# A change to a kernel

A Trainium2 kernel in raw Bass. Each change is traced through the code before it is run; then its result is given, and at the end why.

## The inputs

From the reference program:

~~~python
D_MODEL = 1024
BATCH = 1
SEQ = 256
DEPTH = 1
N_MEM = 256
EPS = 1e-6
NEG = -1e30
A_HEADS = 16
A_HEAD_DIM = 64
A_WIDTH = A_HEADS * A_HEAD_DIM
MOBA_BLOCK = 256
MOBA_TOPK = 3
MOBA_Q_CHUNK = 32
ROPE_THETA = 10000.0
B_HEADS = 8
B_KEY_DIM = 128
B_VAL_DIM = D_MODEL // B_HEADS
B_KEY_WIDTH = B_HEADS * B_KEY_DIM
B_VAL_WIDTH = B_HEADS * B_VAL_DIM
HGRN_CHUNK = 64
X_HEADS = 4
X_HEAD_DIM = D_MODEL // X_HEADS
FFN_HIDDEN = ((8 * D_MODEL + 3 * 256 - 1) // (3 * 256)) * 256
IN_WIDTHS = (A_WIDTH, A_WIDTH, A_WIDTH, B_KEY_WIDTH, B_KEY_WIDTH, B_VAL_WIDTH, B_VAL_WIDTH, D_MODEL, D_MODEL)
IN_WIDTH = A_WIDTH * 3 + B_KEY_WIDTH * 2 + B_VAL_WIDTH * 2 + D_MODEL * 2
DEPTH_2 = 2
CTX_LEN = 256
GRID_W = 64
N_MIXERS = 2
N_LAYERS_A = (DEPTH_2 + 1) // 2
N_LAYERS_B = DEPTH_2 // 2
BRANCH_WIDTH = D_MODEL
DA_HEAD_DIM = 64
DA_HEADS = BRANCH_WIDTH // (2 * DA_HEAD_DIM)
DA_QK_WIDTH = DA_HEADS * 2 * DA_HEAD_DIM
DA_IN_WIDTH = 2 * DA_QK_WIDTH + 2 * BRANCH_WIDTH
def setup_inputs(seed=0):
    out = dict(first_inputs(seed))
    for name, value in second_inputs(seed + 1).items():
        if name != "x":
            out[name + "_2"] = value
    return out
def setup_inputs(seed=0):
    import zlib
    import numpy as np
    out = dict(_drawn_inputs(seed))
    spreads = {}
    factors = {'norm_mix_g': 5.298,
     'hgrn_lb_logits': 2.695,
     'hgrn_norm_g': 7.691,
     'norm_x_g': 8.0,
     'norm_mem_g': 8.0,
     'norm_ffn_g': 3.948,
     'final_norm_g': 2.808,
     'ada_b_2': 2.678,
     'post_g_2': 2.721,
     'a_subln_g_2': 3.35,
     'b_qk_g_2': 8.0}
    for name, (base, spread) in spreads.items():
        noise = np.random.default_rng([zlib.crc32(name.encode()), seed]).standard_normal(out[name].shape)
        drawn = base * np.exp(spread * noise) if base else spread * noise
        out[name] = __import__('jax').numpy.asarray(drawn.astype(out[name].dtype))
    for name, factor in factors.items():
        out[name] = (out[name] * factor).astype(out[name].dtype)
    return out
~~~

## The kernel

This version passes the check below. Parts that the changes do not touch are left out, as marked.

~~~python
import math
from contextlib import ExitStack
import numpy as np
import concourse.bass as bass
from concourse import mybir
F32 = mybir.dt.float32
F32R = mybir.dt.float32r
I32 = mybir.dt.int32
U32 = mybir.dt.uint32
ALU = mybir.AluOpType
ACT = mybir.ActivationFunctionType
AX_X = mybir.AxisListType.X
P = 128
T = 256
D = 1024
DT = D // P
EPS = 1e-6
NEG = -1e30
FFN = 2816
FT = FFN // P
A_HEADS, A_HD = 16, 64
B_HEADS = 8
X_HEADS, X_HD = 4, 256
DA_HEADS, DA_HD = 8, 64
GQ_HEADS, GQ_KV, GQ_HD = 8, 2, 128
LAM_INIT = 0.8 - 0.6 * math.exp(-0.3 * 0)
ADA_TILES = 48
ADA_GROUPS = 3
LEVELS = 7
TWO_PI = 2 * math.pi
PI_A = 6.28125
PI_B = float(np.float32(int((TWO_PI - PI_A) * 2 ** 20) / 2 ** 20))
PI_C = TWO_PI - PI_A - PI_B
ROUND = 1.5 * 2 ** 23
PI_F = 3.1415925
COLS = {}
# ... lines 37 to 42 left out
NCOLS = _at
RAW, HL, LOOK = 7, 4, 3
NLIN = 3
def program(nc, dram, out_dram):
    ctx = ExitStack()
    with ctx:
        base = 16512
        SLAB = DT * T * 4
        at = [base]
        def place(name, shape, dt=F32, offset=None):
            n = int(np.prod(shape[1:])) * 4
            if offset is None:
                offset = at[0]
                at[0] += (n + 31) // 32 * 32
            return nc.alloc_sbuf_tensor_at(name, shape, dt, offset=offset)
# ... lines 58 to 60 left out
        slab0 = at[0]
        at[0] += 14 * SLAB
        def slab(name, i, shape, dt=F32, extra=0):
            return place(name, [P] + shape, dt, slab0 + i * SLAB + extra)
        probs = place("probs", [P, 4, 512])
        probsT = place("probsT", [P, 2, 512])
# ... lines 67 to 72 left out
        mhalf = place("mhalf", [P, 1])
        ident = place("ident", [P, P])
        ones = place("ones", [P, P])
        causal = place("causal", [P, 2 * P])
# ... lines 77 to 84 left out
        lamt = place("lamt", [P, 6])
        coef = place("coef", [P, 4, 8])
        assert at[0] <= 229368, at[0]
        xT = slab("xT", 0, [DT, T])
        XH, XL = slab("XH", 1, [DT, T], F32R), slab("XL", 2, [DT, T], F32R)
        Q, K = slab("Q", 3, [DT, T]), slab("K", 4, [DT, T])
        V = slab("V", 5, [2, D])
        qb, fb, og = slab("qb", 6, [DT, T]), slab("fb", 7, [DT, T]), slab("og", 9, [DT, T])
        ib = slab("ib", 8, [2, D])
        ga, gb = slab("ga", 10, [DT, T]), slab("gb", 11, [DT, T])
        AH, AL = slab("AH", 12, [DT, T], F32R), slab("AL", 13, [DT, T], F32R)
        memT = slab("memT", 0, [DT, T])
        MH, ML = slab("MH", 1, [DT, T], F32R), slab("ML", 2, [DT, T], F32R)
        kh = slab("kh", 3, [DT, T])
        decF, decB = slab("decF", 4, [4, T]), slab("decB", 4, [4, T], F32, SLAB // 2)
        qk = [slab("qk0", 5, [2, 4, T]), slab("qk1", 12, [2, 4, T])]
        KX, VX = slab("KX", 13, [DT, T]), slab("VX", 0, [2, D])
        HH, HLo = slab("HH", 7, [DT, T], F32R), slab("HLo", 8, [DT, T], F32R)
        GH, GL = slab("GH", 1, [DT, T], F32R), slab("GL", 2, [DT, T], F32R)
        hres = slab("hres", 3, [DT, T])
        NH, NL = slab("NH", 5, [DT, T], F32R), slab("NL", 6, [DT, T], F32R)
        QX = slab("QX", 7, [DT, T])
        CH, CL = slab("CH", 8, [DT, T], F32R), slab("CL", 9, [DT, T], F32R)
        FH, FL = slab("FH", 7, [FT, T], F32R), slab("FL", 10, [FT, T], F32R)
        X2, XC = slab("X2", 0, [DT, T]), slab("XC", 1, [DT, T])
        WH, WL = slab("WH", 12, [2, DT, T], F32R), slab("WL", 3, [2, DT, T], F32R)
        silu_c = slab("silu_c", 2, [DT, 32])
        adaT = slab("adaT", 0, [512])
        wideT = [slab("wideT0", 2, [4, 512]), slab("wideT1", 5, [4, 512])]
        Q2, K2 = slab("Q2", 10, [DT, 2 * T]), slab("K2", 8, [DT, 2 * T])
        V2 = slab("V2", 6, [4, D])
        ZH, ZL = slab("ZH", 8, [DT, 2 * T], F32R), slab("ZL", 6, [DT, 2 * T], F32R)
        Y2 = slab("Y2", 12, [DT, 2 * T])
        QB = slab("QB", 10, [DT, T])
        KB = slab("KB", 11, [GQ_KV, 2 * T])
        VB = slab("VB", 11, [4, GQ_KV * GQ_HD], F32, SLAB // 2)
        BH, BL = slab("BH", 8, [DT, T], F32R), slab("BL", 9, [DT, T], F32R)
        YB = slab("YB", 12, [DT, T])
        W3H, W3L = slab("W3H", 6, [2, DT, T], F32R), slab("W3L", 3, [2, DT, T], F32R)
        def psum(name):
            return ctx.enter_context(nc.psum_tensor(name, [P, 512], F32))
        lin = [psum(f"lin{i}") for i in range(NLIN)]
        sc_bank = [psum("score0"), psum("score1")]
        pt_bank, o_bank, sum_bank = psum("pt_bank"), psum("o_bank"), psum("sum_bank")
        da_banks = [sc_bank[0], sc_bank[1], lin[1], lin[2]]
        ada_bank = [sc_bank[0], sc_bank[1], pt_bank]
        hg_banks = [(sc_bank[0], sc_bank[1]), (pt_bank, o_bank)]
        def sem(name):
            return ctx.enter_context(nc.semaphore(name))
        w_landed = [sem(f"w_landed{i}") for i in range(RAW)]
        w_hi_ready, w_lo_ready = sem("w_hi_ready"), sem("w_lo_ready")
        w_used = sem("w_used")
        c_in, c_ready = sem("c_in"), sem("c_ready")
        ada_used, ada_out, ada_turned, ada_ready = (sem(n) for n in ("ada_used", "ada_out", "ada_turned", "ada_ready"))
        lin_out = [sem(f"lin_out{i}") for i in range(NLIN)]
        cols_in = sem("cols_in")
# ... lines 141 to 164 left out
        def col(name, i=0):
            return cols[:, COLS[name][0] + i:COLS[name][0] + i + 1]
        def colr(name):
            a, n = COLS[name]
            return cols[:, a:a + n]
# ... lines 170 to 179 left out
        def evac_pending():
            while pending:
                steps.append(("evac", pending.pop(0)))
        def lin_step(stage, t, kts, feat, op, width, evac, kind="split", part=None):
            pieces = []
            for tt in ([t] if feat else [t, t + 1]):
                k = 0
                while k < kts and part != 1:
                    n = min(DT, kts - k)
                    tile = {"stage": stage, "t": tt, "k": k, "n": n, "kind": kind, "i": len(tiles)}
                    tile["s"] = n_split[0]
                    n_split[0] += 1
                    tiles.append(tile)
                    pieces.append(tile)
                    k += n
            g = n_lin[0]
            n_lin[0] += 1
            stage_last[stage] = g
            slot = len(rot_uses)
            if evac[0] == "silu":
                rot_uses.append(("lin", g + 1))
                n_gate[0] += 1
            elif evac[0] == "zgate":
                n_z[0] += 1
                rot_uses.append(("z", n_z[0]))
            if part == 0:
                n_half[0] += 1
            pos = n_split[0]
            s = {"g": g, "pieces": pieces, "feat": feat, "op": op, "w": width, "evac": evac, "part": part,
                 "t": t, "stage": stage, "pos": pos, "kind": kind, "kts": kts, "half": n_half[0],
                 "slot": slot, "z": n_z[0], "gate": n_gate[0], "first_slot": None if feat or kind != "split" else (pos - 2) % HL}
            assert feat or (pos % 2 == 0)
            if evac[0] == "qk3":
                s["sq"] = new_sq(evac[3], 0, None, width // P, 1)
                lin_sq[0] = s["sq"]
            s["later"] = defer[0]
            steps.append(("lin", s))
            lin_of[stage, t] = g
            if defer[0]:
                pending.append(s)
        def operand(H, L, wide=False, ops=None):
            return {"H": H, "L": L, "wide": wide, "ops": ops}
        def new_norm(n_in, W):
            n = n_norm[0]
            n_norm[0] += 1
            return {"n": n, "inv": 1.0 / n_in, "w": W}
        def new_sq(N, k, src, tts, K):
            m = n_sq[0]
            n_sq[0] += 1
            N["m"] = n_sq[0]
            return {"N": N, "k": k, "src": src, "tts": tts, "K": K, "m": m}
        def sq_step(N, k, src, K=DT, after=None, kind="sq"):
            s = new_sq(N, k, src, N["w"] // P, K)
            s["after"] = after
            s["pos"] = n_split[0]
            if kind == "sq":
                steps.append(("sq", s))
                return
            if k:
                steps.append(("sqmm", N["late"]))
            N["late"] = s
            steps.append(("sqa", s))
        def rt_step(N):
            if "late" in N:
                steps.append(("sqmm", N["late"]))
            steps.append(("rt", {"N": N, "n": N["n"], "tts": N["w"] // P}))
        def bc_step(N):
            N["r"] = n_bc[0]
            n_bc[0] += 1
            steps.append(("bc", {"N": N, "n": N["n"], "r": N["r"], "tts": N["w"] // P, "w": N["w"]}))
        def bc_with(N):
            lin_s = steps[-1][1]
            bc_step(N)
            lin_s["bc"] = steps.pop()[1]
        def gain_step(k, src, gain, H, L, after=None):
            n_op[0] += 1
            n_hi[0] += 1
            steps.append(("gain", {"k": k, "src": src, "gain": gain, "H": H, "L": L, "after": after, "op": n_op[0],
                                   "hi": n_hi[0], "pos": n_split[0]}))
        def shift_step(N, layer, st, src, H, L):
            first = n_op[0]
            n_op[0] += DT
            n_hi[0] += DT
            steps.append(("shift", {"N": N, "layer": layer, "st": st, "src": src, "H": H, "L": L, "op0": first,
                                    "hi0": n_hi[0] - DT, "u0": n_u[0], "pos": n_split[0]}))
            n_u[0] += DT
        def post_step(N, layer, st, y, res, k):
            n_res[0] += 1
            steps.append(("post", {"N": N, "layer": layer, "st": st, "y": y, "res": res, "k": k, "res_n": n_res[0]}))
            return n_res[0]
# ... lines 270 to 275 left out
        def rope_step(dst, halves, cos, sin, after_g=None, after_res=None):
            steps.append(("rope", {"r": n_rope[0], "dst": dst, "half": halves, "cos": cos, "sin": sin,
                                   "after_g": after_g, "after_res": after_res, "slot": len(rot_uses)}))
            n_rope[0] += 1
            rot_uses.append(("rope", n_rope[0]))
        ada_at = [0]
        def ada_some(k):
            for _ in range(k):
                g, kt = divmod(ada_at[0], DT)
                if g == ADA_GROUPS:
                    return
                ada_at[0] += 1
                pair = []
                for half in range(2):
                    n = 2 * DT * g + 2 * kt + half
                    tile = {"stage": "ada", "t": n, "k": 0, "n": DT, "kind": "ada", "i": len(tiles), "a": n}
                    tiles.append(tile)
                    pair.append(tile)
                steps.append(("adamm", {"g": g, "k": kt, "pair": pair, "stream": pair[1]["i"] + 1}))
                if kt == DT - 1:
                    steps.append(("adaout", {"g": g}))
        def ada_turn(g):
            steps.append(("adaturn", {"g": g}))
        def attention(new_units, fill):
# ... lines 300 to 338 left out
        NX = new_norm(D, T)
# ... lines 340 to 345 left out
        XW = operand(XH, XL, ops=ops)
        def feat8(stage, op, evac, width=T, kts=DT, fill=None):
            for t in range(8):
                lin_step(stage, t, kts, True, op, width, evac)
                if fill:
                    fill(t)
# ... lines 352 to 390 left out
        def fill_w():
            for _ in range(3):
                if todo:
                    n, t, ev, feat = todo.pop(0)
                    lin_step(n, t, DT, feat, XW, T, ev)
                    if n == "og_b" and t == 7:
                        steps.append(("gates", {"g": n_lin[0] - 1, "sig": [fb], "silu": [qb, og]}))
        attention([head_a(h) for h in range(A_HEADS)], fill_w)
# ... lines 399 to 403 left out
        NM = new_norm(D, T)
# ... lines 405 to 414 left out
        MW = operand(MH, ML, ops=ops)
        kv = [("k_x", t, ("R", KX, NM), True) for t in range(8)] + [("v_x", t, ("tok", VX, t, NM), False) for t in range(0, 8, 2)]
        ROUNDS = LEVELS + 2
        def hform(i):
            steps.append(("hform", {"grp": i // ROUNDS, "r": i % ROUNDS, "i": i}))
        def hg_norm(pr):
            N = new_norm(P, 512)
            sq_step(N, 0, qb[:, 2 * pr:2 * pr + 2, :], 1, ("hg", 2 * (pr // 2) + 2))
            hg_norms.append(N)
            rt_step(N)
# ... lines 425 to 427 left out
        for i in range(2 * ROUNDS):
# ... lines 429 to 432 left out
            if kv:
                n, t, ev, feat = kv.pop(0)
                lin_step(n, t, DT, feat, MW, T, ev)
                if n == "k_x" and t == 0:
                    bc_with(NM)
            if i % ROUNDS == ROUNDS - 1:
# ... lines 439 to 456 left out
        def residual(stage, op, kts, gain, H, L, beside=None, ada_each=0):
            N = new_norm(D, T)
            ops = []
            for t in range(8):
                ada_some(ada_each)
                lin_step(stage, t, kts, True, op, T, ("add", hres))
                if t == 0 and beside:
                    beside()
                sq_step(N, t, hres[:, t, :], DT, ("g", lin_of[stage, t]), "late")
                if gain:
                    gain_step(t, hres[:, t, :], gain, H[:, t, :], L[:, t, :], ("g", n_lin[0] - 1))
                    ops.append(n_op[0])
            rt_step(N)
            return N, operand(H, L, ops=ops) if gain else None
# ... lines 471 to 473 left out
        def q_x():
            lin_step("q_x", q_todo.pop(0), DT, True, op3, T, ("R", QX, N3))
        q_x()
        bc_with(N3)
        for _ in range(3):
            q_x()
        def head_x(h):
            u = {"segs": [(0, 256, None), (256, 256, None)], "scale": X_HD ** -0.5, "rt": None, "need_q": 2 * h + 1,
                 "mm": [(s * 256, 256, QX[:, 2 * h + k, s * 128:s * 128 + 128], KX[:, 2 * h + k, :], k == 0, k == 1)
                        for s in range(2) for k in range(2)]}
            pv = []
            for dv in range(2):
                for kt in range(2):
                    pv.append((dv * 256, 256, VX[:, kt, h * 256 + dv * 128:h * 256 + dv * 128 + 128],
                               (kt * 256, 256), kt == 0, kt == 1))
            return {"units": [u], "blocks": [(0, 0), (128, 256), (256, 128), (384, 384)], "out": (0, 128), "pv": pv,
                    "copies": [(slice(0, 512), probsT, slice(0, 512))], "first": True, "last": True,
                    "evac": ("split", [(CH[:, 2 * h + dv, :], CL[:, 2 * h + dv, :], slice(dv * 256, dv * 256 + 256))
                                       for dv in range(2)])}
        def fill_x():
            if q_todo:
                q_x()
                q_x()
        attention([head_x(h) for h in range(X_HEADS)], fill_x)
        N4, op4 = residual("wo_x", operand(CH, CL), DT, "norm_ffn", NH, NL)
        steps.append(("silu_c", {}))
        NP = [new_norm(D, T), new_norm(D, T)]
        for t in range(FT):
            if 2 <= t < 2 + 2 * DT:
                ada_some(1)
            if t == 2 + DT + 1:
                ada_turn(0)
            elif t == 2 + 2 * DT + 1:
                ada_turn(1)
            lin_step("gate", t, DT, True, op4, T, ("silu", None, N4))
            if t == 0:
                bc_with(N4)
            lin_step("up", t, DT, True, op4, T, ("up", None, N4))
            if 4 <= t < 4 + DT:
                sq_step(NP[1], t - 4, XC[:, t - 4, :], DT, "ctx", "late")
            elif t == 4 + DT:
                rt_step(NP[1])
        ops_c = []
        def ctx_norm():
            bc_step(NP[1])
            shift_step(NP[1], 0, 1, XC, WH, WL)
            ops_c.extend(n_op[0] - DT + k + 1 for k in range(DT))
        N5, _ = residual("ffn_out", operand(FH, FL), FT, None, None, None, ctx_norm, ada_each=1)
        ada_turn(2)
        bc_step(N5)
        for k in range(DT):
            n_res[0] += 1
            steps.append(("final", {"N": N5, "k": k, "res_n": n_res[0]}))
            sq_step(NP[0], k, X2[:, k, :], DT, ("res", n_res[0]))
        rt_step(NP[0])
        bc_step(NP[0])
        shift_step(NP[0], 0, 0, X2, WH, WL)
        ops2 = [n_op[0] - DT + k + 1 for k in range(DT)]
        W2 = operand(WH, WL, True, ops2)
        for t in range(8):
            lin_step("q_2", t, DT, True, W2, 2 * T, ("act", Q2))
            if t:
                rope_step(Q2[:, t - 1, 0:T], 32, tab2[:, 0, :], tab2[:, 1, :], n_lin[0] - 2)
        for t in range(8):
            lin_step("k_2", t, DT, True, W2, 2 * T, ("act", K2))
            rope_step(K2[:, t - 1, 0:T] if t else Q2[:, 7, 0:T], 32, tab2[:, 0, :], tab2[:, 1, :], n_lin[0] - 2)
        for t in range(0, 8, 2):
            for part in range(2):
                lin_step("v_2", t, DT, False, W2, 2 * T, ("tok", V2, t, None), "split", part)
            if t == 0:
                rope_step(K2[:, 7, 0:T], 32, tab2[:, 0, :], tab2[:, 1, :], n_lin[0] - 3)
        roped_2 = n_rope[0]
        assert ada_at[0] == DT * ADA_GROUPS
        combo_da, unit_da = len(combos), len(units)
        def head_da(h):
            made = []
            vh = [V2[:, i, h * 128:h * 128 + 128] for i in range(4)]
            for part in range(3):
                us = []
                for s in range(2):
                    qq = Q2[64 * s:64 * s + 64, h, :]
                    kk_ = K2[64 * s:64 * s + 64, h, :]
                    if part < 2:
                        segs = [(0, 512, None)]
                        mm = [(0, 512, qq[:, part * 128:part * 128 + 128], kk_, True, True)]
                    else:
                        segs = [(0, 256, None), (256, 256, None)]
                        mm = [(i * 256, 256, qq[:, 256 + i * 128:384 + i * 128], kk_[:, 256:512], True, True)
                              for i in range(2)]
# ... lines 563 to 575 left out
                made.append({"units": us, "blocks": blocks, "out": (0, 128), "pv": pv, "copies": copies, "head": h,
                             "first": True, "last": True, "evac": ("copy", Q2[:, h, :], 512)})
            return made
        heads_before = len(groups)
        sub = []
        fills = [0]
        def sub_norm(h):
            N = new_norm(P, 512)
            sub.append(N)
            sq_step(N, 0, Q2[:, h, :], 1, ("heads", heads_before + h + 1), "late")
        def sub_apply(h):
            bc_step(sub[h])
            n_res[0] += 1
            steps.append(("headn", {"N": sub[h], "dst": Q2[:, h, :], "gain": ("subln", 0), "res_n": n_res[0],
                                    "heads": heads_before + h + 1}))
        def fill_da():
            h, part = divmod(fills[0], 3)
            fills[0] += 1
            if part == 0 and h >= 2:
                sub_apply(h - 2)
            elif part == 1 and h >= 1:
                sub_norm(h - 1)
            elif part == 2 and h >= 1:
                rt_step(sub[h - 1])
        attention([c for h in range(DA_HEADS) for c in head_da(h)], fill_da)
# ... lines 601 to 607 left out
        NY = new_norm(D, 2 * T)
# ... lines 609 to 612 left out
        NQ = [new_norm(D, T), new_norm(D, T)]
        ops3 = []
        def add_y(st, ks):
            res = XC if st else X2
            for k in ks:
                r = post_step(NY, 0, st, Y2[:, k, st * T:(st + 1) * T], res, k)
                sq_step(NQ[st], k, res[:, k, :], DT, ("res", r))
            if ks[-1] == DT - 1:
                rt_step(NQ[st])
        def norm_q(st):
            bc_step(NQ[st])
            shift_step(NQ[st], 1, st, XC if st else X2, W3H, W3L)
            ops3.append([n_op[0] - DT + k + 1 for k in range(DT)])
# ... lines 626 to 632 left out
        def finish(late):
            if late is None:
                return
            steps.append(("sqmm", late["sq"]))
            rt_step(late["N"])
            if late["t"] is not None:
                rope_step(QB[:, late["t"], :], 64, tab2[:, 2, :], tab2[:, 3, :], late["g"])
        def q_tile(t):
            lin_step("q_3", t, DT, True, W3x, T, ("qk3", QB, ("qk_g", 0), q_norms[t]))
            finish(late)
            return {"sq": lin_sq[0], "N": q_norms[t], "g": n_lin[0] - 1, "t": t}
# ... lines 644 to 685 left out
        NZ = new_norm(D, T)
# ... lines 687 to 712 left out
        def after_lin(eng, g):
            for b in range(NLIN):
                uses = len(range(b, g + 1, NLIN))
                if uses:
                    eng.wait_ge(lin_out[b], uses)
        def lin_done(eng, s):
            if s["part"] == 0:
                eng.wait_ge(half_done, s["half"])
            else:
                eng.wait_ge(w_used, s["pos"])
# ... lines 723 to 737 left out
        def half_views(i):
            grp, r = divmod(i, ROUNDS)
            half = 1 << (r - 1)
            cutv = lambda a: a.rearrange("p h (b c) -> p (h b) c", c=2 * half)
            hs = slice(4 * grp, 4 * grp + 4)
            return half, cutv(decF[:, :, :]), cutv(decB[:, :, :]), cutv(qb[:, hs, :]), cutv(kh[:, hs, :]), \
                cutv(qk[i % 2][:, 0, :, :]), cutv(qk[i % 2][:, 1, :, :])
        def key_rounds(i):
            return sum(1 for j in range(i) if j % ROUNDS >= 2)
        def landed(eng, tile):
            eng.wait_ge(w_landed[tile["i"] % RAW], 16 * (tile["i"] // RAW + 1))
        def rot_free(eng, slot):
            if slot >= 2:
                kind, n = rot_uses[slot - 2]
                if kind == "rope":
                    eng.wait_ge(roped, n)
                elif kind == "z":
                    eng.wait_ge(gate_used, n)
                else:
                    eng.wait_ge(lin_out[n % NLIN], n // NLIN + 1)
        block = ctx.enter_context(nc.Block())
        @block.sync
        def _(sp):
# ... lines 761 to 765 left out
            def load(tile):
                i = tile["i"]
                if i >= RAW:
                    old = tiles[i - RAW]
                    if old["kind"] == "split":
                        sp.wait_ge(w_hi_ready, old["s"] + 1)
                        sp.wait_ge(w_lo_ready, old["s"] + 1)
                    else:
                        sp.wait_ge(ada_used, old["a"] + 1)
                n = tile["n"] * P
                sp.dma_start(raw[:, i % RAW, 0:n], dram[tile["stage"]][tile["t"], :, tile["k"] * P:tile["k"] * P + n])\
                    .then_inc(w_landed[i % RAW], 16)
# ... lines 778 to 781 left out
            sp.wait_ge(stored, 16)
        @block.tensor
        def _(pe):
            seen_op = []
            def setup(s):
                pe.wait_ge(tables, 2)
                pe.wait_ge(ms_ready, 1)
                nc.tensor.matmul(sum_bank[:, 0:2], ones[0:64, :], lamt[0:64, 0:2], start=True, stop=True)\
                    .then_inc(tables_pe, 1)
            def linear(s):
                products(s)
                if "bc" in s:
                    bc(s["bc"])
            def products(s):
# ... lines 796 to 810 left out
                H, L, wide = op["H"], op["L"], op["wide"]
                new = op["ops"] is not None and op not in seen_op
                if new:
                    seen_op.append(op)
                two_streams = len(H.shape) == 4
                def moving(X, k):
                    return (X[:, :, k, :] if wide else X[:, 0, k, :]) if two_streams else X[:, k, :]
                def tokens(X, k, tt):
                    if two_streams:
                        return X[:, tt // 2, k, tt % 2 * P:(tt % 2 + 1) * P]
                    return X[:, k, tt * P:(tt + 1) * P]
                for tile in s["pieces"]:
# ... lines 823 to 827 left out
                    for k in range(tile["n"]):
# ... lines 829 to 832 left out
                        if new:
                            pe.wait_ge(op_ready, op["ops"][kk])
                        nc.tensor.matmul(bank[:, 0:W], wh, moving(H, kk), start=first, stop=False)
                        nc.tensor.matmul(bank[:, 0:W], wh, moving(L, kk), start=False, stop=False)
                        last = nc.tensor.matmul(bank[:, 0:W], wl, moving(H, kk), start=False, stop=final)
                    last.then_inc(w_used, 1)
                if s["feat"]:
                    return
                slot = s["first_slot"]
                tts = range(2) if s["part"] is None else range(2 * s["part"], 2 * s["part"] + 2)
                for tt in tts:
                    o = bank[:, tt % 2 * 2 * P:(tt % 2 + 1) * 2 * P]
                    for k in range(DT):
                        wh = w_hi[:, slot:slot + 2, k * P:(k + 1) * P]
                        wl = w_lo[:, slot:slot + 2, k * P:(k + 1) * P]
                        xh, xl = tokens(H, k, tt), tokens(L, k, tt)
                        nc.tensor.matmul(o, xh, wh, start=(k == 0), stop=False)
                        nc.tensor.matmul(o, xh, wl, start=False, stop=False)
                        last = nc.tensor.matmul(o, xl, wh, start=False, stop=(k == DT - 1))
                if s["part"] == 0:
                    last.then_inc(half_done, 1)
                else:
                    last.then_inc(w_used, 2)
            def adamm(s):
                if s["g"] == 0 and s["k"] == 0:
                    pe.wait_ge(c_ready, 1)
                    pe.wait_ge(exped, unit_da)
                for half, tile in enumerate(s["pair"]):
                    landed(pe, tile)
                for half, tile in enumerate(s["pair"]):
                    for b in range(2):
                        r0 = 32 * (2 * half + b)
                        last = nc.tensor.matmul(ada_bank[s["g"]][r0:r0 + 32, :], silu_c[:, s["k"], :],
                                                raw[:, tile["i"] % RAW, b * 512:(b + 1) * 512],
                                                start=s["k"] == 0, stop=s["k"] == DT - 1)
                    last.then_inc(ada_used, 1)
            def adaturn(s):
                pe.wait_ge(ada_out, s["g"] + 1)
                if s["g"]:
                    pe.wait_ge(ada_ready, s["g"])
                for i in range(4):
                    last = nc.tensor.transpose(o_bank[:, i * P:(i + 1) * P], adaT[:, i * P:(i + 1) * P], ident[:, :])
                last.then_inc(ada_turned, 1)
            def sq(s):
                pe.wait_ge(sq_ready, s["m"] + 1)
                if s["k"] == 0:
                    pe.wait_ge(const_in, 80)
                    if s["n_rt"]:
                        pe.wait_ge(ms_ready, s["n_rt"])
                    if s["n_bc"]:
                        pe.wait_ge(rstd_ready, s["n_bc"])
                for tt in range(s["tts"]):
                    last = nc.tensor.matmul(sum_bank[:, 2 * tt:2 * tt + 2], sqr[:, s["m"] % 2, tt * P:(tt + 1) * P],
                                            ones[:, 0:2], start=(s["k"] == 0 and tt == 0),
                                            stop=(s["k"] == s["K"] - 1 and tt == s["tts"] - 1))
                last.then_inc(sq_used, 1)
            def bc(s):
                pe.wait_ge(diag_ready, s["r"] + 1)
                pe.wait_ge(ms_ready, s["n_rt"])
                if s["r"] == 0:
                    pe.wait_ge(tables_act, 2)
                if s["n_bc"]:
                    pe.wait_ge(rstd_ready, s["n_bc"])
                nc.tensor.matmul(sum_bank[:, 0:s["w"]], ones[:, :], diag[:, 0:s["tts"], :], start=True, stop=True)\
                    .then_inc(bc_ready, 1)
            def score(u):
                i = u["u"]
                if i >= 2:
                    pe.wait_ge(exped, i - 1 if i < unit_da + 4 else i + 1 - u["ring"])
# ... lines 902 to 908 left out
                for c0, w, q_, k_, st, sp_ in u["mm"]:
                    last = nc.tensor.matmul(u["bank"][:, c0:c0 + w], q_, k_, start=st, stop=sp_)
                last.then_inc(scored, 1)
            def transp(cb):
                c = cb["c"]
                pe.wait_ge(probs_ready, c + 1)
                if c:
                    pe.wait_ge(pt_ready, c)
                src = probs[:, cb["units"][-1]["u"] % 4, :]
                for c0, d0 in cb["blocks"]:
                    last = nc.tensor.transpose(pt_bank[:, d0:d0 + P], src[:, c0:c0 + P], ident[:, :])
                last.then_inc(transposed, 1)
            def values(cb):
                pe.wait_ge(pt_ready, cb["c"] + 1)
                if cb["first"] and cb["g0"]:
                    pe.wait_ge(heads_out, cb["g0"])
                r0, m = cb["out"]
                for c0, w, v_, b, st, sp_ in cb["pv"]:
                    moving = probsT[:, cb["c"] % 2, b[0]:b[0] + b[1]] if isinstance(b, tuple) else b
                    last = nc.tensor.matmul(o_bank[r0:r0 + m, c0:c0 + w], v_, moving, start=st, stop=sp_)
                last.then_inc(pv_done, 1)
            def hform(s):
                i, r = s["i"], s["r"]
# ... lines 932 to 936 left out
                else:
                    pe.wait_ge(heads_out, att_a_groups)
                if s["grp"] == 1 and r == 1:
                    pe.wait_ge(hg_out, 2)
                banks = hg_banks[i % 2]
                for h in range(4):
# ... lines 943 to 947 left out
                    if r <= LEVELS:
                        for tt in range(2):
                            last = nc.tensor.matmul(b[:, o + tt * P:o + (tt + 1) * P], kv_[:, tt * P:(tt + 1) * P],
                                                    qv[:, tt * P:(tt + 1) * P], start=True, stop=True)
                    else:
                        last = nc.tensor.matmul(b[:, o:o + P], kv_[:, 0:P], qv[:, P:2 * P], start=True, stop=True)
                last.then_inc(hg_scored, 1)
            def hvalues(s):
                grp = s["grp"]
                after_lin(pe, stage_last["g_b"])
                pe.wait_ge(hg_taken, (grp + 1) * (LEVELS + 2))
                for h in range(4):
# ... lines 960 to 962 left out
                    v_ = [ib[:, i, hh * P:(hh + 1) * P] for i in range(2)]
                    nc.tensor.matmul(b[:, o:o + P], v_[0], probs[:, h // 2, o:o + P], start=True, stop=True)
                    nc.tensor.matmul(b[:, o + P:o + 2 * P], v_[0], probs[:, 2, h * P:(h + 1) * P], start=True, stop=False)
                    last = nc.tensor.matmul(b[:, o + P:o + 2 * P], v_[1], probs[:, h // 2, o + P:o + 2 * P],
                                            start=False, stop=True)
                    if h % 2:
                        last.then_inc(hg_pv, 1)
            do = {"setup": setup, "lin": linear, "sq": sq, "sqmm": sq, "bc": bc, "score_mm": score, "transp": transp,
                  "values": values, "hform": hform, "hvalues": hvalues, "adamm": adamm, "adaturn": adaturn}
# ... lines 972 to 975 left out
        def _(pool):
            nc.gpsimd.memset(mhalf[:, :], -0.5).then_inc(pool_const, 1)
            pool.wait_ge(pool_const, 1)
            for kind, s in steps:
# ... lines 980 to 992 left out
                if kind == "load_ctx":
                    pool.wait_ge(w_used, w_out_pos)
                    pool.dma_start(silu_c[:, :, :], dram["c_cols"]).then_inc(c_in, 16)
                    pool.dma_start(XC[:, :, :], dram["ctxT"]).then_inc(ctx_in, 16)
                if kind == "hform" and s["r"] >= 2:
                    i, r = s["i"], s["r"]
                    pool.wait_ge(hg_dec, s["grp"] * LEVELS + r - 1)
# ... lines 1000 to 1004 left out
        def _(act):
            chained = [0]
            split_done = [0]
            scal = nc.scalar
            def chain(ins):
                chained[0] += 1
                ins.then_inc(act_chain, 1)
                act.wait_ge(act_chain, chained[0])
            def split(upto, stream):
                for i in range(split_done[0], min(upto, len(splits))):
                    tile = splits[i]
                    if tile["i"] >= stream + RAW - 3:
                        return
                    landed(act, tile)
                    if i >= HL:
                        act.wait_ge(w_used, i - HL + 1)
                    n = tile["n"] * P
                    scal.copy(w_hi[:, i % HL, 0:n], raw[:, tile["i"] % RAW, 0:n]).then_inc(w_hi_ready, 1)
                    split_done[0] = i + 1
            def setup(s):
                act.wait_ge(tables, 1)
                scal.activation(cs1[:, :, :], cs1[:, :, :], ACT.Sin).then_inc(tables_act, 1)
                act.wait_ge(tables_pe, 1)
                scal.activation(lamt[:, 2:4], sum_bank[:, 0:2], ACT.Exp).then_inc(tables_act, 1)
                act.wait_ge(tables, 4)
                scal.activation(lbt[:, 1:3, :], lbt[:, 1:3, :], ACT.Exp).then_inc(tables_act, 1)
            def silu_c_(s):
                act.wait_ge(c_in, 16)
                scal.activation(silu_c[:, :, :], silu_c[:, :, :], ACT.Silu).then_inc(c_ready, 1)
            def adaout(s):
                act.wait_ge(ada_used, 2 * DT * (s["g"] + 1))
                if s["g"]:
                    act.wait_ge(ada_turned, s["g"])
                scal.copy(adaT[:, :], ada_bank[s["g"]][:, :]).then_inc(ada_out, 1)
            def square(s, src, W):
                m = s["m"]
                if m >= 2:
                    act.wait_ge(sq_used, m - 1)
                dst = sqr[:, m % 2, 0:W]
                if len(src.shape) == 3:
                    dst = dst.rearrange("p (h t) -> p h t", h=src.shape[1])
                scal.activation(dst, src, ACT.Square).then_inc(sq_ready, 1)
            def sq(s):
                source_ready(act, s["after"], s["k"] == 0)
                square(s, s["src"], s["N"]["w"])
            def linear(s):
                g, ev, t, W = s["g"], s["evac"], s["t"], s["w"]
                bank = lin[g % NLIN]
                free = lin_out[g % NLIN]
                if ev[0] == "act":
                    lin_done(act, s)
                    scal.copy(ev[1][:, t, 0:W], bank[:, 0:W]).then_inc(free, 1)
                elif ev[0] == "tok":
                    lin_done(act, s)
                    cs = slice(t * P, (t + 2) * P)
                    if ev[3] is None:
                        a = 0 if s["part"] is None else 2 * s["part"]
                        scal.copy(ev[1][:, a:a + 2, cs], bank[:, :].rearrange("p (t n) -> p t n", t=2)).then_inc(free, 1)
                    else:
                        n = ev[3]["n"]
                        act.wait_ge(rt_ready, ev[3]["rti"] + 1)
                        for tt in range(2):
                            ins = scal.activation(ev[1][:, tt, cs], bank[:, tt * 2 * P:(tt + 1) * 2 * P], ACT.Copy,
                                                  scale=rt[:, n, tt:tt + 1])
                        ins.then_inc(free, 1)
                elif ev[0] == "silu":
                    after_lin(act, g)
                    r = rot[:, s["slot"] % 2, 0:W]
                    scal.activation(r, r, ACT.Silu).then_inc(silu_done, 1)
                elif ev[0] == "zgate":
                    lin_done(act, s)
                    rot_free(act, s["slot"])
                    scal.activation(rot[:, s["slot"] % 2, 0:W], bank[:, 0:W], ACT.Silu).then_inc(free, 1)
                elif ev[0] == "qk3":
                    lin_done(act, s)
                    square(s["sq"], bank[:, 0:W], W)
                    scal.activation(ev[1][:, t, 0:W], bank[:, 0:W], ACT.Copy, scale=col(*ev[2])).then_inc(free, 1)
            def gates_(s):
                after_lin(act, s["g"])
                for a in s["silu"]:
                    scal.activation(a[:, :, :], a[:, :, :], ACT.Silu).then_inc(gates_ready, 1)
                for a in s["sig"]:
                    scal.activation(a[:, :, :], a[:, :, :], ACT.Sigmoid).then_inc(gates_ready, 1)
            def gain(s):
                act.wait_ge(cols_in, 16)
                source_ready(act, "mem" if s["gain"] == "norm_mem" else s["after"], s["k"] == 0)
                if s["pos"]:
                    act.wait_ge(w_used, s["pos"])
                scal.activation(s["H"], s["src"], ACT.Copy, scale=col(s["gain"], s["k"])).then_inc(op_hi, 1)
            def shift(s):
                if s["pos"]:
                    act.wait_ge(w_used, s["pos"])
                for k in range(DT):
                    act.wait_ge(u_ready, s["u0"] + k + 1)
                    scal.activation(s["H"][:, s["st"], k, :], probs[:, k % 2, 0:T], ACT.Identity,
                                    bias=ada[:, 24 * s["layer"] + k, s["st"]:s["st"] + 1]).then_inc(op_hi, 1)
            def rope(s):
                if s["after_g"] is not None:
                    after_lin(act, s["after_g"])
                if s["after_res"]:
                    act.wait_ge(res_ready, s["after_res"])
                r, hf = s["slot"], s["half"]
                rot_free(act, r)
                for p0 in range(0, P, 2 * hf):
                    scal.mul(rot[p0:p0 + hf, r % 2, 0:T], s["dst"][p0 + hf:p0 + 2 * hf, :], -1.0)
                    ins = scal.copy(rot[p0 + hf:p0 + 2 * hf, r % 2, 0:T], s["dst"][p0:p0 + hf, :])
                ins.then_inc(rot_ready, 1)
            def score(u):
                i = u["u"]
                act.wait_ge(maxed, i + 1)
                if i >= 4:
                    act.wait_ge(transposed, units[i - 4]["c"] + 1)
                for j, (c0, w, mask) in enumerate(u["segs"]):
                    dst = probs[:, i % 4, c0:c0 + w]
                    ins = scal.activation(dst, dst if mask is not None else u["bank"][:, c0:c0 + w], ACT.Exp,
                                          bias=stat[:, 0, i % 4, j:j + 1],
                                          scale=u["scale"] if u["rt"] is None else stat[:, 3, i % 4, 0:1],
                                          accum_out=stat[:, 1, i % 4, j:j + 1])
                ins.then_inc(exped, 1)
            def transp(cb):
                act.wait_ge(transposed, cb["c"] + 1)
                if cb["pvo"] >= 2:
                    act.wait_ge(pv_done, cb["pvo"] - 1)
                for src, dst, cs in cb["copies"]:
                    src = pt_bank[:, src]
                    if cs is not None:
                        dst = dst[:, cb["c"] % 2, cs]
                    else:
                        src = src.rearrange("p (a n) -> p a n", a=dst.shape[1])
                    scal.copy(dst, src).then_inc(pt_ready, 1)
            def hvalues(s):
                for j in range(2):
                    act.wait_ge(hg_pv, 2 * s["grp"] + j + 1)
                    a = 4 * s["grp"] + 2 * j
                    scal.copy(qb[:, a:a + 2, :], sc_bank[j][:, :].rearrange("p (h t) -> p h t", h=2))\
                        .then_inc(hg_out, 1)
            do = {"setup": setup, "lin": linear, "sq": sq, "sqa": sq, "gain": gain, "shift": shift, "score_exp": score,
# ... lines 1142 to 1157 left out
        def _(dve):
# ... lines 1159 to 1161 left out
            def chain(ins):
                chained[0] += 1
                ins.then_inc(dve_chain, 1)
                dve.wait_ge(dve_chain, chained[0])
# ... lines 1166 to 1209 left out
            def two_parts(H, L, src):
                chain(vec.tensor_copy(H, src))
                return vec.tensor_sub(L, src, H.bitcast(F32))
            def r_of(N, w):
                dve.wait_ge(rstd_ready, N["r"] + 1)
                return rstd[:, N["r"] % 2, 0:w]
            def linear(s):
                if not s["later"]:
                    evacuate(s)
            def evacuate(s):
# ... lines 1220 to 1238 left out
                elif ev[0] == "zgate":
                    O_, H, L = ev[1:]
# ... lines 1241 to 1254 left out
            def rt_(s):
                w = s["tts"]
                dve.wait_ge(sq_used, s["N"]["m"])
                sums = sum_bank[:, 0:2 * w].rearrange("p (t two) -> p t two", two=2)[:, :, 0]
                vec.tensor_scalar(ms[:, s["n"], 0:w], sums, s["N"]["inv"], EPS, ALU.mult, ALU.add).then_inc(ms_ready, 1)
            def bc(s):
                N, w = s["N"], s["tts"]
                dve.wait_ge(rt_ready, N["rti"] + 1)
                if s["r"]:
                    dve.wait_ge(bc_ready, s["r"])
                dve.wait_ge(const_in, 80)
                r = rt[:, N["n"], 0:w].unsqueeze(2).broadcast_to([P, w, P])
                i_ = ident[:, :].unsqueeze(1).broadcast_to([P, w, P])
                vec.tensor_tensor(diag[:, 0:w, :], i_, r, ALU.mult).then_inc(diag_ready, 1)
                dve.wait_ge(bc_ready, s["r"] + 1)
                vec.tensor_copy(rstd[:, s["r"] % 2, 0:s["w"]], sum_bank[:, 0:s["w"]]).then_inc(rstd_ready, 1)
            def cosr(s):
                dve.wait_ge(tables_act, 1)
                r = rstd[:, 0, 0:T]
                dve.wait_ge(rstd_ready, 1)
                vec.tensor_mul(cs1[:, 0, :], cs1[:, 0, :], r)
                chain(vec.tensor_mul(cs1[:, 1, :], cs1[:, 1, :], r))
            def gain(s):
                dve.wait_ge(op_hi, s["hi"])
                vec.scalar_tensor_tensor(s["L"], s["src"], col(s["gain"], s["k"]), s["H"].bitcast(F32), ALU.mult,
                                         ALU.subtract).then_inc(op_ready, 1)
# ... lines 1281 to 1303 left out
            def adaput(s):
                g = s["g"]
                dve.wait_ge(ada_turned, g + 1)
                got = o_bank[:, :].rearrange("p (i j x) -> p j i x", i=4, j=4)[:, :, :, 0:2]
                b_ = colr("ada_b")[:, 16 * g:16 * g + 16].rearrange("p (j i) -> p j i", j=4).unsqueeze(3)\
                    .broadcast_to([P, 4, 4, 2])
                vec.tensor_tensor(ada[:, 16 * g:16 * g + 16, :].rearrange("p (j i) s -> p j i s", j=4), got, b_, ALU.add)\
                    .then_inc(ada_ready, 1)
# ... lines 1312 to 1325 left out
            def final(s):
                k = s["k"]
                if k == 0:
                    after_lin(dve, stage_last["ffn_out"])
                vec.scalar_tensor_tensor(X2[:, k, :], hres[:, k, :], col("final", k), r_of(s["N"], T), ALU.mult,
                                         ALU.mult).then_inc(res_ready, 1)
            def headn(s):
                w = s["N"]["w"]
                r = r_of(s["N"], w)
                if s["gain"] is None:
                    after_lin(dve, stage_last["k_3"])
                    vec.tensor_mul(s["dst"], s["dst"], r).then_inc(res_ready, 1)
                else:
                    dve.wait_ge(heads_out, s["heads"])
                    vec.scalar_tensor_tensor(s["dst"], s["dst"], lamt[:, 5:6], r, ALU.mult, ALU.mult)\
                        .then_inc(res_ready, 1)
                dve.wait_ge(res_ready, s["res_n"])
            def hgate(s):
                pr = s["pr"]
                r = r_of(s["N"], 512)
                dve.wait_ge(hg_out, 4)
                for j in range(2):
                    h = 2 * pr + j
                    ins = vec.scalar_tensor_tensor(qb[:, h, :], qb[:, h, :], col("hgrn", h), r[:, j * T:(j + 1) * T],
                                                   ALU.mult, ALU.mult)
                chain(ins)
                two = slice(2 * pr, 2 * pr + 2)
                chain(vec.tensor_mul(qb[:, two, :], qb[:, two, :], og[:, two, :]))
                two_parts(HH[:, two, :], HLo[:, two, :], qb[:, two, :]).then_inc(op_ready, 1)
            def rope(s):
                r = rot[:, s["slot"] % 2, 0:T]
                dve.wait_ge(rot_ready, s["r"] + 1)
                if s["r"] >= roped_a:
                    dve.wait_ge(tab_in, 16)
                vec.tensor_mul(s["dst"], s["dst"], s["cos"])
                chain(vec.tensor_mul(r, r, s["sin"]))
                vec.tensor_add(s["dst"], s["dst"], r).then_inc(roped, 1)
# ... lines 1363 to 1405 left out
            def values(cb):
# ... lines 1407 to 1417 left out
                else:
                    vec.tensor_copy(ev[1], o_bank[:, 0:ev[2]]).then_inc(heads_out, 1)
            def hprep(s):
                dve.wait_ge(gates_ready, 3)
                for h in range(B_HEADS):
                    ins = vec.tensor_scalar(fb[:, h, :], fb[:, h, :], lbt[:, 3, h:h + 1], lbt[:, 0, h:h + 1],
                                            ALU.mult, ALU.add)
                chain(ins)
                chain(vec.tensor_scalar(kh[:, :, :], fb[:, :, :], -1.0, 1.0, ALU.mult, ALU.add))
# ... lines 1427 to 1496 left out
def tiled(w):
    k, n = w.shape
    return np.ascontiguousarray(w.reshape(k // P, P, n // P, P).transpose(2, 1, 0, 3).reshape(n // P, P, k))
def feature_major(x):
    return np.ascontiguousarray(x.T.reshape(DT, P, -1).transpose(1, 0, 2))
# ... lines 1502 to 1522 left out
def kernel(**inputs):
# ... lines 1524 to 1528 left out
    def put(name, rows):
        at, n = COLS[name]
        vec[:rows.shape[1], at:at + n] = rows.T
# ... lines 1532 to 1546 left out
    def cut(w, names, widths):
        at = 0
        for n, c in zip(names, widths):
            stages[n] = w[:, at:at + c]
            at += c
# ... lines 1552 to 1565 left out
    dram = {n: nc.dram_tensor(f"in_{n}", v.shape, mybir.dt.from_np(v.dtype), kind="ExternalInput").ap()
            for n, v in arrays.items()}
    out = nc.dram_tensor("out", (P, DT, T), F32, kind="ExternalOutput").ap()
# ... lines 1569 to 1573 left out
~~~

## The check

Each version is built for the chip and then run in the instruction-level simulator with its race detector on. The run must end, and the outputs must be finite and agree with the reference within bounds. A version can fail by a data race, a semaphore race, a deadlock, NaN or inf, wrong values, a read of memory that it has not written, or a refusal by the build. The simulator fills memory that was never written with NaN and refuses most reads of bytes that still belong to an earlier tile.

## Change 1, to the kernel above

~~~diff
--- before.py
+++ after.py
@@ -109,7 +109,7 @@
         X2, XC = slab("X2", 0, [DT, T]), slab("XC", 1, [DT, T])
         WH, WL = slab("WH", 12, [2, DT, T], F32R), slab("WL", 3, [2, DT, T], F32R)
         silu_c = slab("silu_c", 2, [DT, 32])
-        adaT = slab("adaT", 0, [512])
+        adaT = slab("adaT", 2, [512], F32, SLAB // 2)
         wideT = [slab("wideT0", 2, [4, 512]), slab("wideT1", 5, [4, 512])]
         Q2, K2 = slab("Q2", 10, [DT, 2 * T]), slab("K2", 8, [DT, 2 * T])
         V2 = slab("V2", 6, [4, D])
@@ -499,12 +499,10 @@
         steps.append(("silu_c", {}))
         NP = [new_norm(D, T), new_norm(D, T)]
         for t in range(FT):
-            if 2 <= t < 2 + 2 * DT:
+            if 2 <= t < 2 + 2 * DT and t % 2 == 0:
                 ada_some(1)
-            if t == 2 + DT + 1:
+            elif t == 2 + 2 * DT + 1:
                 ada_turn(0)
-            elif t == 2 + 2 * DT + 1:
-                ada_turn(1)
             lin_step("gate", t, DT, True, op4, T, ("silu", None, N4))
             if t == 0:
                 bc_with(N4)
@@ -519,11 +517,11 @@
             shift_step(NP[1], 0, 1, XC, WH, WL)
             ops_c.extend(n_op[0] - DT + k + 1 for k in range(DT))
         N5, _ = residual("ffn_out", operand(FH, FL), FT, None, None, None, ctx_norm, ada_each=1)
-        ada_turn(2)
         bc_step(N5)
         for k in range(DT):
             n_res[0] += 1
             steps.append(("final", {"N": N5, "k": k, "res_n": n_res[0]}))
+            ada_some(1)
             sq_step(NP[0], k, X2[:, k, :], DT, ("res", n_res[0]))
         rt_step(NP[0])
         bc_step(NP[0])
@@ -532,6 +530,8 @@
         W2 = operand(WH, WL, True, ops2)
         for t in range(8):
             lin_step("q_2", t, DT, True, W2, 2 * T, ("act", Q2))
+            if t in (2, 4):
+                ada_turn(t // 2)
             if t:
                 rope_step(Q2[:, t - 1, 0:T], 32, tab2[:, 0, :], tab2[:, 1, :], n_lin[0] - 2)
         for t in range(8):
~~~

### Trace

1. Hunks in order.
- `adaT` goes from slab 0 to slab 2 plus `SLAB // 2`; 512 floats.
- Gate/up loop: `ada_some(1)` runs on even t only; `ada_turn(0)` goes from t=11 to t=19; `ada_turn(1)` leaves the loop.
- After `ffn_out`, `ada_turn(2)` is gone. The `final` loop gains `ada_some(1)` between each `final` step and its `sq_step`.
- q_2 loop: `ada_turn(1)` at t=2 and `ada_turn(2)` at t=4. Touched: `ada_bank`, `o_bank`, `ada_used`, `ada_out`, `ada_turned`, `ada_ready`, the `raw` ring.

2. Does the new `adaT` overlap live bytes? SLAB = 8·256·4 = 8192, so `adaT` lies at bytes 4096..6143 of slab 2. `silu_c` is 8·32·4 = 1024 bytes, at 0..1023: disjoint. `GL` fills slab 2, but `load_ctx` does `pool.wait_ge(w_used, w_out_pos)` before `c_in`, and every adamm follows `c_ready`, so the first `adaout` write is later than that wait. `XC` is slab 1 and `WL` slabs 3 and 4. `wideT0` covers slab 2 whole, but its first copies belong to the differential attention, which follows both late turns in PE order and waits `transposed`. `X2` in slab 0 no longer meets `adaT`. The placement holds.

3. Do the pairs still add up? Gate loop: t = 2, 4, ..., 16 gives 8 pairs, group 0, k = 0..7; `adaout(0)` comes at t=16. At t=19 the first condition is false and the `elif` gives `ada_turn(0)`. `ffn_out` with `ada_each=1`: 8 pairs, group 1, and `adaout(1)` at t=7. The `final` loop: 8 pairs, group 2, and `adaout(2)` at k=7. The sum is 24 = `DT * ADA_GROUPS`, so the assert holds.

4. Does the raw ring still turn in the dense stretch? The `final` loop has 16 ada tiles in a row. Load i waits `ada_used` of tile i-7 if that is an ada tile, else `w_hi_ready` and `w_lo_ready` of it, and the PE raises `ada_used` per tile in order. A pair needs two slots of seven. The split bound `stream + RAW - 3` is computed from positions in the same list. Nothing blocks here in the printed lines.

5. Is the data of group 0 there in time? `shift_step(NP[1], 0, 1, ...)` reads `ada` columns at 24·layer + k for the bias, so 0..7 of layer 0; group 0 fills 0..15. Its turn at t=19 precedes `ctx_norm` in `ffn_out`. The DVE half of shift is left out. Layer 0 post columns from group 1 are needed only after attention. Order is plausible there.

6. Do the `adaT` handshakes follow the new order? ACT: `if s["g"]: act.wait_ge(ada_turned, s["g"])`. PE: `last.then_inc(ada_turned, 1)` once per `adaturn`.
- g=0: no wait on `ada_turned`. `ada_out` = 1; turn 0 at t=19 makes `ada_turned` = 1.
- g=1: `adaout(1)` waits `ada_turned >= 1`, met. `ada_out` = 2.
- g=2: `adaout(2)` waits `ada_turned >= 2`. The second increment comes from `adaturn(1)`, which sits after `lin_step("q_2", 2, ...)`. In the step list the order is: adamm(2, 7), `adaout(2)`, sq for k=7, rt, bc, shift, q_2 t=0, 1, 2, adaturn(1).

7. Can the PE reach `adaturn(1)` while ACT stands at `adaout(2)`? After adamm(2, 7) comes PE `sq` for NP[0], k=7: `pe.wait_ge(sq_ready, s["m"] + 1)`. Its increment is ACT's `scal.activation(dst, src, ACT.Square).then_inc(sq_ready, 1)`, issued after `adaout(2)`. Could an earlier square fill it? `sq_ready` counts one per square and the wait asks for m+1, so exactly that square is required. The PE stops.

8. Even past that, q_2 t=0 waits `op_ready` for operands made from ACT's shift, behind the same wait. No other printed line increments `ada_turned`. The DVE stands at `rt_` on `sq_used`. The old order had turn 1 at gate t=19, ahead of `adaout(2)` in `ffn_out`, so the wait was met.

9. The ACT dispatch loop is partly left out (lines 1142 to 1157). `adaout` is defined for ACT and the printed engine loops walk `steps` in order. The Trainium skill's PSUM page calls the ScalarE queue strict FIFO, so a later square cannot pass the blocked copy.

10. The remaining place: the turns at q_2 t=2 and t=4 write `o_bank`, with `ada_out` and `ada_ready` waits; turn 2 waits `ada_ready >= 2`, which `adaput(1)` gives. No fault of its own appears there.

11. Weighing: placement, counts and ring close. The cycle is certain on every schedule: ACT `adaout(2)` needs `adaturn(1)` on the PE, which needs the ACT square behind `adaout(2)`. No race or bad read is met before it. Forecast: a deadlock near the end of the `final` loop.

Verdict before the run: it deadlocks (chance of passing: 4 in 100).

### Result

The version deadlocked.

~~~text
DeadlockException: Deadlock detected!
simulate(): machine quiescent with 27 timeline(s) still parked — deadlock:
  core 0 I-10554: parked on SemWait { wait: SyncWait { sync_type: semaphore, id: 132, ant_name: Some("ms_ready"), wait_mode: sem_ge_imm, wait_value: Some(11), wait_reg: None }, receive_overhead_ns: 35 }
  core 0 I-12048: parked on SemWait { wait: SyncWait { sync_type: semaphore, id: 114, ant_name: Some("ada_turned"), wait_mode: sem_ge_imm, wait_value: Some(2), wait_reg: None }, receive_overhead_ns: 8 }
[cut]
~~~

## Trying a fix

Step 7 found it: `ada_turned` >= 2 at I-12048 is `adaout(2)`, whose increment waits behind the missing square. By count, `ms_ready` >= 11 is `NP[0]`, stalled downstream; the message is cut. Turn 1 must precede the last pair; the `ffn_out` boundary already has group 1 copied.

~~~diff
--- before.py
+++ after.py
@@ -518,4 +518,5 @@
             ops_c.extend(n_op[0] - DT + k + 1 for k in range(DT))
         N5, _ = residual("ffn_out", operand(FH, FL), FT, None, None, None, ctx_norm, ada_each=1)
+        ada_turn(1)
         bc_step(N5)
         for k in range(DT):
@@ -531,6 +532,6 @@
         for t in range(8):
             lin_step("q_2", t, DT, True, W2, 2 * T, ("act", Q2))
-            if t in (2, 4):
-                ada_turn(t // 2)
+            if t == 4:
+                ada_turn(2)
             if t:
                 rope_step(Q2[:, t - 1, 0:T], 32, tab2[:, 0, :], tab2[:, 1, :], n_lin[0] - 2)
~~~

`adaout(1)` comes before turn 1, and turn 1 now comes before `adaout(2)` in every engine's step list, so each wait has an earlier supplier. `ada_ready` still protects `o_bank`, and turn 2 stays at q_2 t=4. The remaining risk is the left-out code: a DVE wait on `ada_ready`, the weight ring's split bound over sixteen dense tiles, or an unordered reuse of `o_bank` by the attention. These look less likely than a pass. Chance of passing: 84 in 100.

The patched version passed the check.

The run confirms that each wait is met with turn 1 at the `ffn_out` boundary, in the simulator; the patched version was not run on a chip. The patch cures the fault and gives up turn 1's place in the q_2 loop. Inside the `final` loop, any place before the k=7 pair would also precede `adaout(2)`. "Turn 1 must precede the last pair" was too strict: between the k=7 pair and its `sq_step` the turn would also be free of the cycle, since the PE would reach it without any ACT work behind `adaout(2)` (not run). Giving `ms_ready` >= 11 to `NP[0]` "by count" rests on left-out `hg_norm` calls, so it is likely only.

## Why change 1 failed

The rule comes from the code: the single `adaT` may be overwritten for group g only after g turns, so the PE must be able to reach turn g-1 without work that ACT has queued behind `adaout` of group g. A turn that stands before that `adaout` in the step list meets this here. Before the change, turn 1 in the gate loop at t=19 kept that order, ahead of group 2's copy in `ffn_out`. A chip would hang as well (not run).

The trace in hindsight. Steps 6 and 7 decided it, and they hold. Step 5 ended on "plausible" because the DVE half of shift and the post step are left out; step 9 leaned on the unseen dispatch loop, and the message bears it out. The patched version keeps the placement of `adaT` and the dense pairs, so its pass settles in the simulator the doubts of steps 2, 4 and 5. Of step 10 it settles turn 2 at q_2 t=4. The `ms_ready` wait in the message was not foreseen, though step 8 placed DVE at `rt_`, its likely source.

To carry over. When a step that frees a single buffer is moved later in a shared step list, check for each reuse that the freeing step still precedes the waiting one, or that the engine which frees it needs nothing queued behind that wait.
